# A change to a kernel

A Trainium2 kernel in raw Bass. Each change is traced through the code before it is run; then its result is given, and at the end why.

## The inputs

From the reference program:

~~~python
D_MODEL = 1024
BATCH = 1
SEQ = 512
DEPTH = 1
HEAD_DIM = 64
MIX_WIDTH = D_MODEL
ATTN_WIDTH = MIX_WIDTH // 2
FOURIER_WIDTH = MIX_WIDTH - ATTN_WIDTH
N_FOURIER_GROUPS = FOURIER_WIDTH // HEAD_DIM
N_Q_HEADS = ATTN_WIDTH // HEAD_DIM
Q_PER_KV = 4
N_KV_HEADS = N_Q_HEADS // Q_PER_KV
KV_WIDTH = N_KV_HEADS * HEAD_DIM
IN_PROJ_WIDTH = FOURIER_WIDTH + ATTN_WIDTH + 2 * KV_WIDTH
WINDOW = 128
BLOCK = 128
N_BUCKETS = 32
MAX_DISTANCE = 128
N_EXPERTS = 16
CAPACITY_FACTOR = 2
D_EXPERT = 1024
N_ADA = 6
EPS = 1e-6
DEPTH_2 = 2
BLOCK_Q = 128
NORM_EPS = 1e-6
MLA_HEADS = 8
MLA_Q_RANK = 256
MLA_KV_RANK = 128
MLA_NOPE = 64
MLA_ROPE = 32
MLA_V = 64
ROPE_BASE = 10000.0
DIFF_HEADS = 4
DIFF_QK = 64
DIFF_V = 2 * DIFF_QK
DIL_CONFIGS = ((128, 1), (512, 4), (2048, 16))
DIL_GROUPS = len(DIL_CONFIGS)
DIL_HEADS_PER_GROUP = 4
SB_HEADS = 4
D_FF = 2816
CONV_WIDTH = 3
EVEN_IN = sum(EVEN_SPLITS)
EVEN_OUT = MLA_HEADS * MLA_V + DIFF_HEADS * DIFF_V
SB_QKV = SB_HEADS * HEAD_DIM
def setup_inputs(seed=0):
    out = dict(first_inputs(seed))
    for name, value in second_inputs(seed + 1).items():
        if name != "x":
            out[name + "_2"] = value
    return out
def setup_inputs(seed=0):
    import zlib
    import numpy as np
    out = dict(_drawn_inputs(seed))
    spreads = {}
    factors = {'norm_mix_g': 8.0,
     'norm_ffn_g': 5.161,
     'b_fourier': 2.827,
     'q_norm_g': 8.0,
     'k_norm_g': 8.0,
     'sink': 8.0,
     'ev_cq_g_2': 6.716,
     'ev_ckv_g_2': 3.635,
     'ev_lam_k2_2': 34.176,
     'ffn_conv_b_2': 16.749,
     'ev_lam_q1_2': 8.0,
     'ev_lam_k1_2': 8.0,
     'ev_lam_q2_2': 5.296,
     'ev_subln_g_2': 8.0,
     'ev_post_g_2': 6.221,
     'od_pre_g_2': 5.303,
     'od_post_g_2': 6.708,
     'ffn_pre_g_2': 3.275,
     'ffn_post_g_2': 4.685}
    for name, (base, spread) in spreads.items():
        noise = np.random.default_rng([zlib.crc32(name.encode()), seed]).standard_normal(out[name].shape)
        drawn = base * np.exp(spread * noise) if base else spread * noise
        out[name] = __import__('jax').numpy.asarray(drawn.astype(out[name].dtype))
    for name, factor in factors.items():
        out[name] = (out[name] * factor).astype(out[name].dtype)
    return out
~~~

## The kernel

This version passes the check below. Parts that the changes do not touch are left out, as marked.

~~~python
import math
from contextlib import ExitStack
import numpy as np
import concourse.bass as bass
from concourse import mybir
F32 = mybir.dt.float32
F32R = mybir.dt.float32r
ALU = mybir.AluOpType
ACT = mybir.ActivationFunctionType
AX_X = mybir.AxisListType.X
P = 128
S = 512
# ... lines 13 to 15 left out
HD = 64
# ... lines 17 to 24 left out
MLA_H, NOPE, ROPE, VD = 8, 64, 32, 64
# ... lines 26 to 54 left out
def shape_constants():
# ... lines 56 to 60 left out
    table["head_ones"] = np.kron(np.eye(2), np.ones((HD, HD))).astype(f)
# ... lines 62 to 65 left out
    half = ROPE // 2
    for i in range(ROPE):
        swap[NOPE + (i + half) % ROPE, NOPE + i] = 1
    table["rope_swap"] = swap
    table["slot"] = np.broadcast_to(np.arange(HD, dtype=f), (P, HD)).copy()
# ... lines 71 to 73 left out
    for g, (w, dil) in enumerate(DILS):
        ok = (rel <= 0) & (-rel <= w) & (-rel % dil == 0)
        table[f"dil{g}"] = np.where(ok, 0, NEG).astype(f)
# ... lines 77 to 81 left out
    rc[NOPE:NOPE + ROPE] = np.concatenate([cos, cos])
    rs[NOPE:NOPE + ROPE] = np.concatenate([-sin, sin])
    table["rope_sin"] = rs
    chan = np.zeros((P, 2 * HD))
    a = 2 * np.pi * np.outer(np.arange(HD), np.arange(HD)) / HD
    norm = 1 / math.sqrt(S * HD)
    chan[:HD] = np.concatenate([np.cos(a), -np.sin(a)], axis=1) * norm
# ... lines 89 to 109 left out
def build(nc, t, out, CONST_AT, stop=99):
    VEC = vec_columns()
    with ExitStack() as ctx:
# ... lines 113 to 115 left out
        def sem(name):
            if name not in sems:
                sems[name] = ctx.enter_context(nc.semaphore(name))
            return sems[name]
        def alias(name, shape, before=0):
# ... lines 121 to 143 left out
        LOW_EV, LOW_OD, LOW_FF = 0, 2 * 6 * S + TT * 12 * HD + 4 * S + TT * SB_H * HD, (FT + 8) * S
        low_ev, low_od, low_ff = (alias(f"low_{n}", [P, DT, S], at) for n, at in (("ev", LOW_EV), ("od", LOW_OD), ("ff", LOW_FF)))
        work = sb("work", [P, WORK])
        bank = [ctx.enter_context(nc.psum_tensor(f"bank{i}", [P, S], F32)) for i in range(8)]
# ... lines 148 to 186 left out
        lam_b = a.take(4, HD)
        lam_p = a.take(2, HD)
# ... lines 189 to 198 left out
        wf = a.take(8 * HD)
        relb = a.take(N_HEADS)
        bias_row = a.take(BIAS_W)
        s1 = a.take(3, 3 * P)
        pt1 = a.take(2, 3 * P)
# ... lines 204 to 232 left out
        s2 = a.take(4, S)
        pt2 = a.take(2, S)
# ... lines 235 to 244 left out
        v3 = a.take(TT, 12 * HD)
        sq3 = a.take(2, S)
        sk3 = a.take(2, S)
        sv3 = a.take(TT, SB_H * HD)
# ... lines 249 to 329 left out
        for j in range(2):
            v = slab_view(len(slabs)).rearrange("p (k r b c) -> p k r b c", k=DT, r=2, b=2)
            pieces = [(v[:, :, r, b, :], w_in[:, S + 256 * b + 128 * j + HD * r:S + 256 * b + 128 * j + HD * r + HD]
# ... lines 333 to 344 left out
        for j in range(4):
# ... lines 346 to 348 left out
            for b in range(2):
                r0 = S + 256 * b
                pieces.append((v[64 * b:64 * b + 64, 4:8, :],
                               w_out[r0:r0 + 256, cs].rearrange("(k p) n -> p k n", p=HD)))
# ... lines 353 to 364 left out
                k0 = w - 8
            x = x[0].rearrange("(q e) r n -> q e r n", e=2)
            return x[pair, e, k0 * 2 * P:(k0 + 1) * 2 * P, :].rearrange("(k p) n -> p k n", p=P)
        GU_BANK = (3, 0)
        SCATTER_BANK = (2, 5, 6, 7)
        moe_base = list(slot_count)
        for m in range(MOE_N):
            plan([None], sem("moe_used"), m + 1)
        ew = t["ev_w_in_2"][0]
        ev_cq = plan_cols(ew, 0, 256, sem("evin_done"), 2)
        ev_kv = plan_cols(ew, 256, 160, sem("evin_done"), 4)
        ev_dq = [plan_cols(ew, 416 + 256 * j, 256, sem("evin_done"), 4 + 2 * (j + 1)) for j in range(2)]
        ev_dk = [plan_cols(ew, 928 + 256 * j, 256, sem("evin_done"), 8 + 2 * (j + 1)) for j in range(2)]
        ev_dv = [plan_cols(ew, 1440 + 256 * j, 256, sem("evin_done"), 12 + TT * (j + 1)) for j in range(2)]
        ev_uq = plan_cols(t["ev_w_uq_2"][0], 0, 768, sem("mlaq_done"), MLA_H)
        ev_ukv = plan_cols(t["ev_w_ukv_2"][0], 0, 1024, sem("mlak_done"), MLA_H + TT)
        ev_out = [plan_cols(t["ev_w_out_2"][0], 256 * j, 256, sem("out2_done"), 2 * (j + 1)) for j in range(4)]
        def plan_ffn(i):
            up, down = [], []
            wu, wd = t["ffn_w_up_2"][i], t["ffn_w_down_2"][i]
            for j in range(FT):
                v = viewed(SLAB, lambda x: x.rearrange("p (k b c) -> p k b c", k=DT, b=2))
                pieces = [(v[:, :, b, :], wu[:, D_FF * b + P * j:D_FF * b + P * j + P]
                           .rearrange("(k p) n -> p k n", p=P)) for b in range(2)]
                up.append((plan(pieces, sem(f"up{i}_done"), 2 * (j + 1)), v))
            for j in range(FT // 2):
                down.append(plan_rows(wd, 2 * j, 2, sem(f"down{i}_used"), 2 * (j + 1)))
            return up, down
        ffn_w = [plan_ffn(0)]
        ow = t["od_w_in_2"][0]
        od_qk = [plan_cols(ow, 256 * j, 256, sem("odin_done"), 2 * (j + 1)) for j in range(6)]
        od_v = [plan_cols(ow, 1536 + 256 * j, 256, sem("odin_done"), 12 + TT * (j + 1)) for j in range(3)]
        od_sqk = [plan_cols(ow, 2304 + 256 * j, 256, sem("odin_done"), 24 + 2 * (j + 1)) for j in range(2)]
        od_sv = plan_cols(ow, 2816, 256, sem("odin_done"), 28 + TT)
        od_out = [plan_cols(t["od_w_out_2"][0], 512 * j, 512, sem("out3_done"), 4 * (j + 1)) for j in range(2)]
        ffn_w.append(plan_ffn(1))
        EV_SPLIT = split([ev_cq, ev_kv] + ev_dq + ev_dk + ev_dv)
        UP_SPLIT, DOWN_SPLIT = [0, 0], [0, 0]
        UP_SPLIT[0], DOWN_SPLIT[0] = split(ffn_w[0][0]), split(ffn_w[0][1])
        OD_SLABS = od_qk + od_v + od_sqk + [od_sv]
        OD_SPLIT = split(OD_SLABS)
        UP_SPLIT[1], DOWN_SPLIT[1] = split(ffn_w[1][0]), split(ffn_w[1][1])
        def half(v, i, n=HD):
            return v[n * (i % 2):n * (i % 2) + n]
        win_units = []
        for h in range(N_HEADS):
            r, kv = h % 4, h // 4
            for i in range(TT):
                k0, k2 = max(0, i - 1), min(TT, i + 2)
                w = (k2 - k0) * P
                b0 = (k0 - (i - 1)) * P
                rows = [[(half(q1, kv)[:, r, P * i:P * i + P], half(k1, kv)[:, P * k0:P * k2],
                          bias1[:, h, b0:b0 + w], 0, w)]]
                vals = [v1[:, k, HD * kv:HD * kv + HD] for k in range(k0, k2)]
                win_units.append((rows, vals, half(ymix, kv)[:, 4 + r, P * i:P * i + P], HD, h))
        mla_units = []
        for h in range(MLA_H):
            for i in range(TT):
                w = P * (i + 1)
                rows = [[(q_mla[0:96, h, P * i:P * i + P], k_mla[0:96, h, 0:w], causal[:, S - w:S], 0, w)]]
                vals = [v_mla[:, k, VD * h:VD * h + VD] for k in range(i + 1)]
                mla_units.append((rows, vals, half(ymix, h)[:, h // 2, P * i:P * i + P], VD, None))
        diff_units = []
        for h in range(DIFF_H):
            for i in range(TT):
                w = P * (i + 1)
                rows = [[(half(dq, r)[:, h, P * i:P * i + P], half(dk, r)[:, h, 0:w], dbias[:, S - w:S], S * r, w)]
                        for r in range(2)]
                vals = [dv[:, k, DIFF_V * h:DIFF_V * h + DIFF_V] for k in range(i + 1)]
                diff_units.append((rows, vals, ymix[:, 4 + h, P * i:P * i + P], DIFF_V, None))
        dil_units = []
        for h in range(DIL_H):
            for i in range(TT):
                segs, vals, at = [], [], 0
                for g in range(3):
                    hd = g * DIL_H + h
                    k0 = max(0, i - 1) if g == 0 else 0
                    w = P * (i + 1 - k0)
                    segs.append((half(q3, hd)[:, hd // 2, P * i:P * i + P], half(k3, hd)[:, hd // 2, P * k0:P * (i + 1)],
                                 bias3[:, g, S - w:S], at, w))
# ... lines 445 to 452 stand in the diff
        for att in (WIN_A, MLA_A, DIFF_A, DIL_A):
            FIRST_UNIT[att[0]] = n
            n += len(att[1])
# ... lines 456 to 465 stand in the diff
                        pe.wait_ge(sem("att_scores_out"), u0 + u - len(sbank) + 1)
                    b = 0
                    for row in units[u][0]:
                        for q, k, _, _, w in row:
                            mm = pe.matmul(bank[sbank[u % len(sbank)][b]][:, 0:w], q, k, start=True, stop=True)
                            b += 1
# ... lines 472 to 479 stand in the diff
                    for j in range(len(units[u][1])):
# ... lines 481 to 488 stand in the diff
                    vals, vd = units[u][1], units[u][3]
                    for j, v in enumerate(vals):
                        mm = pe.matmul(bank[obank[u % 2]][0:vd, 0:P], v, pt[u % 2][:, P * j:P * j + P],
                                       start=(j == 0), stop=(j == len(vals) - 1))
                    mm.then_inc(sem("att_pv"), 1)
        LAG = 1
        ONE_ROW_BEFORE = {"win": (), "mla": ("win",), "diff": (), "dil": ("win", "mla")}
        def attention_act(act, att, before_unit=None):
            name, units, _, s, pt, sbank, tbank, obank = att
            n, u0 = len(units), FIRST_UNIT[name]
            i0 = sum(len(a[1]) for a in (WIN_A, MLA_A, DIL_A) if a[0] in ONE_ROW_BEFORE[name])
            one = len(units[0][0]) == 1
            for step in range(n + 2 + LAG):
                if step < n:
                    u = step
                    if before_unit:
                        before_unit(u)
                    act.wait_ge(sem("att_max"), u0 + u + 1)
                    if name == "win":
                        h = units[u][4]
                        act.activation(st_sink[:, u % 2:u % 2 + 1], sink_b[:, h:h + 1], ACT.Exp,
                                       bias=st_neg[:, u % 2, 0:1])
                    for r, row in enumerate(units[u][0]):
                        a0, w = row[0][3], sum(x[4] for x in row)
                        e = act.activation(s[:, u % s.shape[1], a0:a0 + w], s[:, u % s.shape[1], a0:a0 + w], ACT.Exp,
                                           bias=st_neg[:, u % 2, r:r + 1], accum_out=st_den[:, u % 2, r:r + 1])
                    e.then_inc(sem("att_exp"), 1)
                if one and 0 <= step - 1 < n:
                    u = step - 1
                    act.wait_ge(sem("att_inverse"), i0 + u + 1)
                    p0 = s[:, u % s.shape[1], 0:P * len(units[u][1])]
                    act.activation(p0, p0, ACT.Copy, scale=st_rec[:, u % 2, 0:1]).then_inc(sem("att_probs"), 1)
                if 0 <= step - 1 - LAG < n:
                    u = step - 1 - LAG
                    act.wait_ge(sem("att_turned"), u0 + u + 1)
                    if u >= 2:
                        act.wait_ge(sem("att_pv"), u0 + u - 1)
                    nb = len(units[u][1])
                    for j in range(0, nb, 4):
                        w = P * min(4, nb - j)
                        c = act.activation(pt[u % 2][:, P * j:P * j + w], bank[tbank[u % len(tbank)][j // 4]][:, 0:w],
                                           ACT.Copy)
                    c.then_inc(sem("att_pt"), 1)
                if step - 2 - LAG >= 0:
                    u = step - 2 - LAG
                    act.wait_ge(sem("att_pv"), u0 + u + 1)
                    vd = units[u][3]
                    act.activation(units[u][2], bank[obank[u % 2]][0:vd, 0:P], ACT.Copy).then_inc(sem("att_out"), 1)
        def attention_dve(dve, mark, att, before_unit=None):
            name, units, scale, s, pt, sbank, tbank, obank = att
            n, u0 = len(units), FIRST_UNIT[name]
            nr = len(units[0][0])
            def seen(value):
                dve.wait_ge(sem("dve_link"), value)
            for step in range(n + 1):
                u, v = step, step - 1
                if step < n:
                    if before_unit:
                        before_unit(u)
                    dve.wait_ge(sem("att_scores"), u0 + u + 1)
                    if u >= s.shape[1]:
                        dve.wait_ge(sem("att_turned"), u0 + u - s.shape[1] + 1)
                    b = 0
                    for row in units[u][0]:
                        for _, _, bias, a0, w in row:
                            o = dve.scalar_tensor_tensor(s[:, u % s.shape[1], a0:a0 + w], bank[sbank[u % len(sbank)][b]][:, 0:w],
                                                         scale, bias, ALU.mult, ALU.add)
                            b += 1
                    o.then_inc(sem("att_scores_out"), 1)
                    dve.wait_ge(sem("att_scores_out"), u0 + u + 1)
                    for r, row in enumerate(units[u][0]):
                        a0, w = row[0][3], sum(x[4] for x in row)
                        m = dve.reduce_max(st_max[:, u % 2, r:r + 1], s[:, u % s.shape[1], a0:a0 + w], AX_X)
                    max_there = mark(m)
                if v >= 0:
                    dve.wait_ge(sem("att_exp"), u0 + v + 1)
                    if name == "win":
                        seen(mark(dve.tensor_tensor(st_den[:, v % 2, 0:1], st_den[:, v % 2, 0:1], st_sink[:, v % 2:v % 2 + 1],
                                                    ALU.add)))
                    if nr == 1:
                        if v >= 2:
                            dve.wait_ge(sem("att_probs"), u0 + v - 1)
                        dve.reciprocal(st_rec[:, v % 2, 0:1], st_den[:, v % 2, 0:1]).then_inc(sem("att_inverse"), 1)
                    else:
                        rec_there = mark(dve.reciprocal(st_rec[:, v % 2, 0:nr], st_den[:, v % 2, 0:nr]))
                if step < n:
                    seen(max_there)
                    if name == "win":
# ... lines 577 to 688 left out
        def start_late_pe(pe, step, name, tiles):
# ... lines 690 to 696 left out
            for k in range(DT):
                pe.wait_ge(sem("x_low"), DT * LATE.index(name) + k + 1)
                for i, (g, st, mv, m, w) in enumerate(tiles):
# ... lines 700 to 703 left out
                    if k == DT - 1:
                        mm.then_inc(sem(f"{step}_done"), 1)
# ... lines 706 to 713 left out
        def late_out_dve(dve, step, i, o, m, w, tile=None, scale=1.0):
            dve.wait_ge(sem(f"{step}_done"), i + 1)
# ... lines 716 to 720 left out
            e.then_inc(sem(f"{step}_copied"), 1)
# ... lines 722 to 724 left out
        def out_norm_act(act, step, name, o):
            for k in range(DT):
                copy_out(act, step, k, 4, o[:, k, :], P, S)
                act.wait_ge(sem(f"{step}_copied"), k + 1)
# ... lines 729 to 732 left out
        NORM_QK = [([x], head_ones, 1.0 / HD) for x in q1_tiles + [k1]]
# ... lines 734 to 754 left out
        def start_pe(pe, banks, tiles, kts, after=None):
# ... lines 756 to 783 left out
        def copy_out(eng, name, i, nb, o, m, w, scale=1.0):
            eng.wait_ge(sem(f"{name}_done"), i + 1)
            src = bank[i % nb][0:m, 0:w]
# ... lines 787 to 829 left out
        def sb_values_pe(pe, h):
            pe.wait_ge(sem("sb_weights"), h + 1)
            for kt in range(TT):
                mm = pe.matmul(bank[4][0:HD, P * kt:S], sv3[:, kt, HD * h:HD * h + HD], sb_part(sb_a[h % 2], kt),
# ... lines 834 to 849 left out
        def sb_out_act(act, h):
            act.wait_ge(sem("sb_pv"), h + 1)
            act.activation(half(ymix, h)[:, 2 + h // 2, :], bank[4][0:HD, :], ACT.Copy).then_inc(sem("sb_out"), 1)
# ... lines 853 to 950 left out
        def _(pool):
            for o, name in ((qg_col, "q_norm_g"), (kg_col, "k_norm_g")):
                for b in range(2):
                    pool.dma_start(o[HD * b:HD * b + HD], t[name].rearrange("a n -> n a")).then_inc(sem("gain_loaded"), 16)
            pool.dma_start(subln_g, t["ev_subln_g_2"].rearrange("a n -> n a")).then_inc(sem("gain_loaded"), 16)
            pool.dma_start(sink_b, t["sink"].to_broadcast([P, N_HEADS])).then_inc(sem("gain_loaded"), 16)
            for i, name in enumerate(("ev_lam_q1_2", "ev_lam_k1_2", "ev_lam_q2_2", "ev_lam_k2_2")):
                pool.dma_start(lam_b[:, i, :], t[name].to_broadcast([P, HD])).then_inc(sem("lam_loaded"), 16)
            if stop >= 2:
# ... lines 960 to 965 left out
                pool.dma_start(wf[0:HD].rearrange("c (g d) -> c g d", g=8), t["w_fourier"][0].rearrange("g c d -> c g d"))\
# ... lines 967 to 979 left out
        def _(pe):
# ... lines 981 to 1023 left out
            if stop >= 2:
# ... lines 1025 to 1034 left out
                for c in range(2):
                    mm = pe.matmul(bank[4 + c][0:HD, :], cd[0:HD, HD * c:HD * c + HD], wf[0:HD, :], start=True, stop=True)
# ... lines 1037 to 1054 left out
            if stop >= 3:
                pe.wait_ge(sem("four_copied"), TT)
                pe.wait_ge(*scaled("qk", 5))
                attention_pe(pe, WIN_A, lambda u: ada_slab(DT + u // 2) if u % 2 else None)
            if stop >= 4:
                pe.wait_ge(*att_end("win", "out"))
# ... lines 1061 to 1093 left out
            if stop >= 6:
# ... lines 1095 to 1112 left out
                def gate_up_pe(i, e, w):
                    v = moe_loaded(i, 8 * e + w)
                    for k2 in range(2):
                        k = 2 * (w // 2) + k2
                        for c in range(2):
                            mm = pe.matmul(bank[GU_BANK[e] + w % 2][HD * c:HD * c + HD, :], x_in[:, k, HD * e:HD * e + HD],
# ... lines 1119 to 1125 left out
                def down_pe(i, e, w):
                    v = moe_loaded(i, 16 + 4 * e + w)
                    for k2 in range(2):
                        k = 2 * w + k2
                        for c in range(2):
                            mm = pe.matmul(bank[6 + e][HD * c:HD * c + HD, :], act_T[:, e, k % 4, HD * (k // 4):HD * (k // 4) + HD],
# ... lines 1132 to 1167 left out
            if stop >= 7:
# ... lines 1169 to 1196 left out
                project_pe(pe, "mlak", [0, 1, 2, 3],
                           [(g, [vv[:, h, 0:NOPE]], [ckv], NOPE, S) for h in range(MLA_H)]
                           + [(g, [ckv[:, P * i:P * i + P]], [vv[:, :, NOPE:NOPE + VD]], P, S) for i in range(TT)])
                pe.wait_ge(sem("mlak_copied"), MLA_H + TT)
                pe.wait_ge(sem("krope_ready"), 1)
                attention_pe(pe, MLA_A)
                pe.wait_ge(*att_end("mla", "out"))
                attention_pe(pe, DIFF_A)
                pe.wait_ge(*att_end("diff", "out"))
# ... lines 1206 to 1239 left out
            if stop >= 9:
# ... lines 1241 to 1245 left out
                pe.wait_ge(*att_end("dil", "out"))
                out3_tiles = [features(gv, ymix, P * c) for gv in od_out for c in range(4)]
                for step in range(-1, SB_H):
                    if step >= 0:
                        sb_after_pe(pe, step)
                    if step == -1:
                        sb_scores_pe(pe, 0)
                        sb_scores_pe(pe, 1)
                    elif step + 2 < SB_H:
                        sb_scores_pe(pe, step + 2)
                    if step == SB_H - 1:
                        start_pe(pe, [0, 1, 2, 3], out3_tiles, 2)
                    if step >= 0:
                        sb_values_pe(pe, step)
# ... lines 1260 to 1271 left out
        def _(act):
# ... lines 1273 to 1317 left out
            if stop >= 2:
# ... lines 1319 to 1323 left out
                for c in range(2):
                    w = bank[4 + c][0:HD, :].rearrange("p (f b d) -> p f b d", b=2, d=HD)
                    for b in range(2):
                        act.activation(chan_w[HD * b:HD * b + HD, c, :, HD * b:HD * b + HD], w[:, :, b, :], ACT.Copy)\
# ... lines 1328 to 1335 left out
            if stop >= 3:
                attention_act(act, WIN_A, lambda u: ada_rows(1) if u == 2 * DT + 4 else None)
# ... lines 1338 to 1355 left out
            if stop >= 6:
# ... lines 1357 to 1364 left out
                def pair_act(i, last):
# ... lines 1366 to 1371 left out
                    for e in range(2):
                        act.wait_ge(sem("moe_used"), i * (2 * E_SLABS) + 16 + 4 * (e + 1))
                        for c in range(2):
                            act.activation(y_e[HD * e:HD * e + HD, S * c:S * c + S], bank[6 + e][HD * c:HD * c + HD, :], ACT.Copy)\
# ... lines 1376 to 1386 left out
            if stop >= 7:
# ... lines 1388 to 1402 left out
                for h in range(MLA_H):
                    act.wait_ge(sem("mlak_done"), h + 1)
                    act.activation(k_mla[0:NOPE, h, :], bank[h % 4][0:NOPE, :], ACT.Copy).then_inc(sem("mlak_copied"), 1)
# ... lines 1406 to 1408 left out
                attention_act(act, MLA_A)
                attention_act(act, DIFF_A)
                act.wait_ge(*att_end("diff", "out"))
# ... lines 1412 to 1446 left out
            if stop >= 9:
# ... lines 1448 to 1451 left out
                act.wait_ge(*att_end("dil", "out"))
                act.wait_ge(*att_end("dil", "turned"))
# ... lines 1454 to 1470 left out
        def _(dve):
# ... lines 1472 to 1504 left out
            if stop >= 3:
                dve.wait_ge(sem("bias_copied"), N_HEADS)
                attention_dve(dve, mark, WIN_A)
# ... lines 1508 to 1541 left out
            if stop >= 6:
                dve.wait_ge(sem("pos_ready"), 1)
                slot_row = cst("slot").unsqueeze(1).unsqueeze(1).to_broadcast([P, TT, 2, HD])
                h4 = hot.rearrange("p i (e c) -> p i e c", e=2)
                g4 = hot_g.rearrange("p i (e c) -> p i e c", e=2)
                def hot_dve(i):
                    pe2 = pos[:, :, bass.ds(i * 2, 2)].unsqueeze(3).to_broadcast([P, TT, 2, HD])
                    af2 = aff[:, :, bass.ds(i * 2, 2)].unsqueeze(3).to_broadcast([P, TT, 2, HD])
# ... lines 1550 to 1569 left out
            if stop >= 7:
# ... lines 1571 to 1586 left out
                R = slice(NOPE, NOPE + ROPE)
# ... lines 1588 to 1598 left out
                dve.tensor_copy(k_mla[R, :, :], tmp_a[R, :].unsqueeze(1).to_broadcast([ROPE, MLA_H, S]))\
# ... lines 1600 to 1605 left out
                attention_dve(dve, mark, MLA_A)
                dve.wait_ge(*att_end("mla", "turned"))
# ... lines 1608 to 1654 left out
            if stop >= 9:
# ... lines 1656 to 1659 left out
                for i, (o, m, w) in enumerate(odin_out):
                    if i == 12:
                        inverse_columns_dve(dve, link, "odpre")
                    late_out_dve(dve, "odin", i, o, m, w, None if w == S else i % TT,
                                 HD ** -0.5 if sq_at <= i < sq_at + 2 else 1.0)
# ... lines 1665 to 1669 left out
                def dil_bias(u):
                    if u % TT == 0:
                        h = u // TT
                        for g in range(3):
                            hd = g * DIL_H + h
                            link(dve.scalar_tensor_tensor(bias3[:, g, :], rel, dsl[hd], cst(f"dil{g}"), ALU.mult, ALU.add))
                attention_dve(dve, mark, DIL_A, dil_bias)
                dve.wait_ge(*att_end("dil", "pv"))
# ... lines 1678 to 1708 left out
~~~

## The check

Each version is built for the chip and then run in the instruction-level simulator with its race detector on. The run must end, and the outputs must be finite and agree with the reference within bounds. A version can fail by a data race, a semaphore race, a deadlock, NaN or inf, wrong values, a read of memory that it has not written, or a refusal by the build. The simulator fills memory that was never written with NaN and refuses most reads of bytes that still belong to an earlier tile.

## Change 1, to the kernel above

~~~diff
--- before.py
+++ after.py
@@ -445,8 +445,8 @@
                     vals += [v3[:, k, HD * hd:HD * hd + HD] for k in range(k0, i + 1)]
                     at += w
                 dil_units.append(([segs], vals, half(ymix, h)[:, h // 2, P * i:P * i + P], HD, h))
-        WIN_A = ("win", win_units, HD ** -0.5, s1, [pt1[:, i, :] for i in range(2)], [[0], [1]], [[2], [3]], [4, 5])
-        MLA_A = ("mla", mla_units, (NOPE + ROPE) ** -0.5, s2, [pt2[:, i, :] for i in range(2)], [[0], [1]], [[2], [3]], [4, 5])
+        WIN_A = ("win", win_units, HD ** -0.5, s1, [pt1[:, i, :] for i in range(2)], [[0], [1], [5]], [[2], [3]], [4, 4])
+        MLA_A = ("mla", mla_units, (NOPE + ROPE) ** -0.5, s2, [pt2[:, i, :] for i in range(2)], [[0], [1], [6], [7]], [[2], [3]], [4, 5])
         DIFF_A = ("diff", diff_units, 64 ** -0.5, s2_diff, [pt2[:, i, :] for i in range(2)], [[0, 1], [2, 3]], [[4], [5]], [6, 7])
         DIL_A = ("dil", dil_units, HD ** -0.5, s3, pt3, [[0, 1, 2]], [[3, 4, 5]], [6, 7])
         FIRST_UNIT, n = {}, 0
@@ -456,10 +456,12 @@
         def att_end(name, what):
             n = {a[0]: len(a[1]) for a in (WIN_A, MLA_A, DIFF_A, DIL_A)}[name]
             return sem(f"att_{what}"), FIRST_UNIT[name] + n
+        AHEAD = {"win": 3, "mla": 3, "diff": 2, "dil": 2}
         def attention_pe(pe, att, after_scores=None):
             name, units, _, s, pt, sbank, tbank, obank = att
             n, u0 = len(units), FIRST_UNIT[name]
-            for step in range(n + 3 + LAG):
+            ahead = AHEAD[name]
+            for step in range(n + 1 + ahead):
                 if step < n:
                     u = step
                     if u >= len(sbank):
@@ -472,8 +474,8 @@
                     mm.then_inc(sem("att_scores"), 1)
                     if after_scores:
                         after_scores(u)
-                if 0 <= step - 2 - LAG < n:
-                    u = step - 2 - LAG
+                if 0 <= step - ahead < n:
+                    u = step - ahead
                     pe.wait_ge(sem("att_probs"), u0 + u + 1)
                     if u >= len(tbank):
                         pe.wait_ge(sem("att_pt"), u0 + u - len(tbank) + 1)
@@ -481,8 +483,8 @@
                         mm = pe.transpose(bank[tbank[u % len(tbank)][j // 4]][:, P * (j % 4):P * (j % 4) + P],
                                           s[:, u % s.shape[1], P * j:P * j + P], ident)
                     mm.then_inc(sem("att_turned"), 1)
-                if step - 3 - LAG >= 0:
-                    u = step - 3 - LAG
+                if step - ahead - 1 >= 0:
+                    u = step - ahead - 1
                     pe.wait_ge(sem("att_pt"), u0 + u + 1)
                     if u >= 2:
                         pe.wait_ge(sem("att_out"), u0 + u - 1)
~~~

### Trace

1. The hunks, in order.
 - WIN_A: score banks go from [[0],[1]] to [[0],[1],[5]]. Output banks go from [4, 5] to [4, 4].
 - MLA_A: score banks gain [6] and [7]. Output banks stay [4, 5].
 - New AHEAD table: win 3, mla 3, diff 2, dil 2. The step count in `attention_pe` becomes n + 1 + ahead.
 - The transpose stage moves to `step - ahead`. It touches att_probs, att_pt, att_turned and the tbank banks.
 - The value stage moves to `step - ahead - 1`. It touches att_pt, att_out, att_pv and the obank banks.

2. Arithmetic of the new stages. LAG is 1, so the old transpose distance was 3, the old value distance 4 and the old range n + 4. Win and mla keep exactly those numbers. Diff and dil drop to 2 and 3, with range n + 3. The last value unit n-1 falls at step n + 2, which is the last step. No unit is lost.

3. Score banks of win. PE waits `sem("att_scores_out"), u0 + u - len(sbank) + 1`. For u=3 this is u0+1, so unit 0 has been read out of bank 0 before unit 3 overwrites it. For u=5 it is u0+3, so unit 2 has left bank 5. At the last unit, 31 (8 heads × 4 tiles), it is u0+29, which means unit 28, and 28%3 = 31%3 = 1. DVE indexes with the same `u % len(sbank)`. Mla with four banks works the same way: u=4 waits for u0+1. The rotation closes.

4. Could win's deeper lookahead hang on its three s slots? DVE at u=3 waits for att_turned u0+1, which PE posts at step 3 after scores(3). Scores(3) needs only scores_out u0+1, already posted by DVE step 0. The transpose of unit 0 needs probs(0), from ACT step 1 after the inverse in DVE step 1. A middle trip, u=10: DVE needs turned(7), posted at PE step 10 behind scores(10), which needs scores_out(7). Probs(7) comes at ACT step 8, behind turned(5) and pv(4) of ACT step 7, both in PE step 8. Every dependency points backward, so no cycle.

5. Could diff or dil hang at distance 2? At PE step u the transpose of u-2 waits for probs(u-2). In dil that is ACT step u-1, which needs max(u-1) and inverse(u-2), both DVE step u-1. Scores(u-1) was issued in the previous PE step. ACT step u-2 needs turned(u-4) and pv(u-5), which are PE steps u-2. Diff rotates two score pairs and its probabilities need ACT's Exp (att_exp) and DVE work on units already scored. The slot counts of s2_diff and s3 are not printed, but transposing earlier only relaxes DVE's att_turned wait. No cycle shows.

6. Bank 5 as a score bank at win's start. Scores(2) writes it with no scores_out wait. An earlier use is the `bank[4 + c]` product that ACT copies into chan_w. PE waits four_copied and scaled("qk", 5) before the attention. The intermediate projection lines are left out, so whether they use bank 5 cannot be settled here. The same holds for banks 6 and 7 before mla; nothing printed contradicts those choices.

7. Does bank 5 clash inside win? Transposes use 2 and 3, and values now use only 4. With outputs moved off bank 5, scores are its sole user among the attention stages. The bank used by ada_slab is left out.

8. Output bank of win. The write is `mm = pe.matmul(bank[obank[u % 2]][0:vd, 0:P], ...)`, now bank 4, partitions 0:64, columns 0:128 for every u. The read is ACT's `act.activation(units[u][2], bank[obank[u % 2]][0:vd, 0:P], ACT.Copy)`, followed by att_out. The question is what separates out(u-1) from pv(u).

9. PE's guard is `if u >= 2: pe.wait_ge(sem("att_out"), u0 + u - 1)`. For u=1 there is no att_out wait at all. For u=2 the value is u0+1, covering out(0) only, while bank 4 then holds unit 1. For u=31 it is u0+30, covering out through unit 29, while unit 30 is the one to protect. The wait is built for two alternating banks and is one unit short for one bank.

10. Could att_pt close it? PE also waits for att_pt u0+u+1. In `attention_act`, pt(u) is issued at ACT step u+2. In that same step, later in program order, comes out(step-3) = out(u-1). So pt(u)'s increment precedes out(u-1). For u=1: ACT step 3 does pt(1), then waits att_pv u0+1 and copies unit 0 from bank 4. PE step 5 waits att_pt u0+2, posted just before that copy, and starts pv(1) into bank 4.

11. Does another PE wait in between help? PE step 5 first issues scores(5), which waits for scores_out(2), and the transpose of unit 2, which waits for probs(2) and pt(0). Probs(2) is ACT step 3, issued before pt(1). None is posted after out(0). DVE steps up to 5 do not wait on att_out either. The next thing that could imply out(0) is any ACT increment from step 4, and pv(1) needs none. Scores(5) and transpose(2) only delay PE and order nothing.

12. Consequence: pv(1) with start=True overwrites the 64×128 region while ACT may still be reading unit 0. The Trainium skill's PSUM page states that a TensorE write and a ScalarE read on one bank and quadrant at once raise PSUM_COLLISION, and that the hardware does not arbitrate. The pair is unordered at every unit from 1 to 31.

13. Remaining places. Mla's outputs alternate over [4, 5], where the att_out guard of u-1 is exact. Diff begins after att_end("mla","out"), which implies every mla score bank was read, so its use of 6 and 7 is ordered. The st_* slots keep their existing waits.

14. Weighing: no cycle and no illegal operand precedes the win phase. The missing order between out(u-1) and pv(u) on bank 4 exists in the dependency graph on every schedule, and unit 1 meets it first. Wrong values are only a possible later effect. The forecast is a data race on bank 4 in the windowed attention.

Verdict before the run: it fails with a data race (chance of passing: 3 in 100).

### Result

The version failed with a data race.

~~~text
PsumBankConflict: PSUM bank conflict (core 0): PE WRITE(bank4) and the earlier Activation READ(bank4) both use PSUM bank 4, partitions 0-31, and nothing orders them: the earlier instruction is Activation instruction #121 and engine PE is only synchronized with Activation instructions through #120.
Prior Instruction I-8431 : ACT Activation wait:S[att_pv]>=1 out=[dt.float32@hT_set+2048:[[4096, 64], [1, 128]]] in=[dt.float32@bank4_set:[[512, 64], [1, 128]], 0, 1, 0] func=ActivationFunctionType.Copy  update:S[att_out]++1
Current Instruction I-1013 :  PE Matmult wait:S[att_pt]>=2 out=[dt.float32@bank4_set:[[512, 64], [1, 128]]] in=[dt.float32@work_set+15880:[[20000, 128], [1, 128]], dt.float32@work_set+4608:[[20000, 128], [1, 64]]] start_tensor_calc=True stop_tensor_calc=False tile_size=(128, 64) tile_position=(0, 0) 
~~~

## Trying a fix

Steps 9 and 10 found it: Activation #121, waiting att_pv>=1, is unit 0's output copy; the Matmult waiting att_pt>=2 is pv(1). The repair must order reuse of win's one output bank; deriving the wait's distance from obank keeps bank 5 for scores.

~~~diff
--- before.py
+++ after.py
@@ -487,6 +487,7 @@
                     u = step - ahead - 1
                     pe.wait_ge(sem("att_pt"), u0 + u + 1)
-                    if u >= 2:
-                        pe.wait_ge(sem("att_out"), u0 + u - 1)
+                    gap = len(set(obank))
+                    if u >= gap:
+                        pe.wait_ge(sem("att_out"), u0 + u - gap + 1)
                     vals, vd = units[u][1], units[u][3]
                     for j, v in enumerate(vals):
~~~

For win the gap is 1, so pv(u) waits for att_out u0+u, which covers out(u-1). That copy sits in ACT step u+2 and needs pv(u-1) from PE step u+3, before pv(u) in step u+4, so no cycle forms. The other phases keep gap 2 and their old count. The remaining risk is mla's scores in banks 6 and 7, some of whose earlier readers are left out; the odds still favour a pass. Chance of passing: 77 in 100.

The patched version passed the check.

The pass confirms that the fault was a guard one unit short for win's single output bank, which the patched version keeps; the patched version was not run on a chip. The patch cures the fault: `gap` is 1 for win and 2 elsewhere, the old guard's distance. It gives up the overlap of win's copy out(u-1) with pv(u), which one output bank cannot safely have while every unit uses partitions 0:64 of it. No other printed place needs mending.

## Why change 1 failed

The rule is that a write to a PSUM bank and another engine's earlier reads of it in the same quadrant must be ordered, so, unless another wait gives that order, the guard must cover the copy of the latest earlier unit in that bank. It follows from the collision rule on the Trainium skill's PSUM page, so a chip is exposed too. Before the change, alternation over `[4, 5]` protected these lines: unit 1 wrote bank 5, and unit 2 returned to bank 4 after out(0).

The trace in hindsight. Steps 9 and 10 decided it, and both hold: the guard was one unit short, and pt(1) was posted before out(0). Step 11 found no other wait in PE step 5 that closes the gap. It did not weigh the `ada_slab` call after scores(5), whose lines are left out; the message settles that for unit 1, since PE was synchronized with Activation only through #120. For later units whose PE step calls `ada_slab`, the claim of step 12 still rests on those lines.

Step 6 left banks 5, 6 and 7 open because of left-out lines. The patched version keeps bank 5 for win's scores and banks 6 and 7 for mla's, and its pass settles all three in the simulator. That pass also confirms steps 4 and 5: neither win's three score banks nor the distance of 2 in diff and dil hangs.

To carry over. When a change lets an output return to a PSUM bank after fewer units, recompute the reader wait for that distance, and check whether the consumer posts the semaphore the writer does wait on before it reads the old bank.
